# A change to a kernel

A Trainium2 kernel in Tile for eight cores. Each change is traced through the code before it is run; then its result is given, and at the end why.

## The inputs

From the reference program:

~~~python
D_MODEL = 1024
BATCH = 1
SEQ = 512
DEPTH = 2
HEAD_DIM = 64
ROPE_THETA = 10000.0
NORM_EPS = 1e-6
D_FF = 4 * D_MODEL
Q_BLOCK = 128
A_HEADS = D_MODEL // (2 * HEAD_DIM)
IDX_HEADS = 4
DSA_TOPK = 256
B_HEADS = D_MODEL // (2 * HEAD_DIM)
B_KV_GROUPS = 2
CMP_BLOCK = 32
CMP_STRIDE = 16
CMP_HIDDEN = 256
SLC_BLOCK = 64
SLC_TOPN = 16
WINDOW = 512
C_HEADS = D_MODEL // (2 * HEAD_DIM)
EVEN_SPLITS = (A_HEADS * HEAD_DIM, HEAD_DIM, HEAD_DIM, IDX_HEADS * HEAD_DIM, HEAD_DIM, IDX_HEADS, B_HEADS * HEAD_DIM, 6 * B_KV_GROUPS * HEAD_DIM, 3 * B_HEADS)
EVEN_IN = sum(EVEN_SPLITS)
EVEN_MIX = (A_HEADS + B_HEADS) * HEAD_DIM
ODD_MIX = C_HEADS * 2 * HEAD_DIM
ODD_IN = 3 * ODD_MIX
kernel_name = 'hybrid_dsa_nsa_diffattn_trunk'
_drawn_inputs = setup_float32
def setup_float32(seed: int = 0) -> dict:
    key = jax.random.key(0)
    ks = jax.random.split(key, 16)
    ne = (DEPTH + 1) // 2
    no = DEPTH // 2
    def nrm(k, shape, fan_in):
        return jax.random.normal(k, shape, jnp.float32) * (fan_in ** -0.5)
    def gain(k, shape):
        return 1.0 + 0.05 * jax.random.normal(k, shape, jnp.float32)
    return {
        'x': jax.random.normal(ks[0], (BATCH, SEQ, D_MODEL), jnp.float32),
        'mix_norm_g': gain(ks[1], (DEPTH, D_MODEL)),
        'mlp_norm_g': gain(ks[2], (DEPTH, D_MODEL)),
        'even_w_in': nrm(ks[3], (ne, D_MODEL, EVEN_IN), D_MODEL),
        'even_cmp_pe': 0.02 * jax.random.normal(ks[4], (ne, 2, CMP_BLOCK, HEAD_DIM), jnp.float32),
        'even_cmp_w1': nrm(ks[5], (ne, 2, CMP_BLOCK * HEAD_DIM, CMP_HIDDEN), CMP_BLOCK * HEAD_DIM),
        'even_cmp_w2': nrm(ks[6], (ne, 2, CMP_HIDDEN, HEAD_DIM), CMP_HIDDEN),
        'even_w_out': nrm(ks[7], (ne, EVEN_MIX, D_MODEL), EVEN_MIX),
        'odd_w_in': nrm(ks[8], (no, D_MODEL, ODD_IN), D_MODEL),
        'odd_lambda': 0.1 * jax.random.normal(ks[9], (no, 4, HEAD_DIM), jnp.float32),
        'odd_subln_g': gain(ks[10], (no, 2 * HEAD_DIM)),
        'odd_w_out': nrm(ks[11], (no, ODD_MIX, D_MODEL), ODD_MIX),
        'mlp_w_up': nrm(ks[12], (DEPTH, D_MODEL, D_FF), D_MODEL),
        'mlp_w_down': nrm(ks[13], (DEPTH, D_FF, D_MODEL), D_FF),
        'final_norm_g': gain(ks[14], (D_MODEL,)),
    }
def setup_float32(seed=0):
    import zlib
    import numpy as np
    out = dict(_drawn_inputs(seed))
    spreads = {}
    factors = {'even_cmp_pe': 8.0, 'odd_lambda': 8.0}
    for name, (base, spread) in spreads.items():
        noise = np.random.default_rng([zlib.crc32(name.encode()), seed]).standard_normal(out[name].shape)
        drawn = base * np.exp(spread * noise) if base else spread * noise
        out[name] = jnp.asarray(drawn.astype(out[name].dtype))
    for name, factor in factors.items():
        out[name] = (out[name] * factor).astype(out[name].dtype)
    return out
def setup_inputs():
    return {k: jnp.asarray(v).astype(jnp.bfloat16) for k, v in setup_float32(0).items()}
~~~

## The kernel

This version passes the check below. Parts that the changes do not touch are left out, as marked.

~~~python
import math
import numpy as np
import concourse.bass as bass
from concourse import mybir
from concourse.kernels.custom_comms import mesh
F32 = mybir.dt.float32
BF = mybir.dt.bfloat16
ALU = mybir.AluOpType
ACTF = mybir.ActivationFunctionType
AXL = mybir.AxisListType
AX = ("core_a", "core_b", "hbm")
GROUPS = [list(range(8))]
BIG = 1.0e30
EPS = 1e-6
LAMBDA_INIT = 0.8 - 0.6 * math.exp(-0.3)
def DBG(tc, name, ap):
    pass
def input_shard_spec():
    return {
        "x": (None, AX, None),
        "mlp_w_up": (None, None, AX),
        "mlp_w_down": (None, AX, None),
    }
def _tables():
# ... lines 25 to 33 left out
    ident = np.eye(128, dtype=np.float32)
    shared = np.concatenate([cosT, sinT], axis=1).astype(np.float32)
    core = np.zeros((8, 128, 416), np.float32)
    cmask = np.zeros((8, 128, 512), np.float32)
# ... lines 38 to 61 left out
    bft[:, 7] = bft[:, 1] + bft[:, 6]
    return shared, core, cmask.astype(ml_dtypes.bfloat16), bft.astype(ml_dtypes.bfloat16)
def kernel(tc, ins, outs):
    from contextlib import ExitStack
    with ExitStack() as es:
        _body(tc, ins, outs[0], es)
def _body(tc, ins, out, es):
    nc = tc.nc
    pool = es.enter_context(tc.sbuf_pool(name="main", bufs=1))
    tmp = es.enter_context(tc.sbuf_pool(name="tmp", bufs=2))
    psp = es.enter_context(tc.psum_pool(name="psum", bufs=8))
    V, S, T, P = nc.vector, nc.scalar, nc.tensor, nc.gpsimd
    def sb(shape, dt, name, tag=None):
        return pool.tile(shape, dt, name=name, tag=tag or name)
    def tt(shape, dt, name, bufs=2):
        return tmp.tile(shape, dt, name=name, tag=name, bufs=bufs)
    def ps():
        return psp.tile([128, 512], F32, name="ps", tag="ps")
    def psb():
        return psp.tile([128, 1024], BF, name="psb", tag="ps")
# ... lines 82 to 92 left out
    nc.scalar.dma_start(out=bft[:, 0:1, :], in_=bft_d[:, 0:1, :])
    ident, e2a, ones, rperm, tri, sel, e2b, e2s = (bft[:, i, :] for i in range(8))
    E2 = (e2a, e2b)
    w_in = ins["even_w_in"][0].rearrange("(k p) c -> p k c", p=128)
    chunks = [(512, 964), (1476, 1988), (1988, 2268), (964, 1476), (0, 512)]
    wch = [sb([128, 8, b - a], BF, f"w{i}") for i, (a, b) in enumerate(chunks)]
    def load_half(i, hk):
        a, b = chunks[i]
        nc.sync.dma_start(out=wch[i][:, hk : hk + 7 : 2, :], in_=w_in[:, hk : hk + 7 : 2, a:b])
    def load_chunk(i):
        load_half(i, 0)
        load_half(i, 1)
# ... lines 105 to 116 left out
    cm = sb([128, 512], BF, "cm")
    shared = sb([128, 1024], F32, "shared")
    pe = sb([32, 128], BF, "pe")
    cw1 = sb([128, 2, 16, 256], BF, "cw1")
# ... lines 121 to 125 left out
    def hold(dst, src):
        P.tensor_copy(out=dst, in_=src)
    def load_mlp(l, src):
        u = sb([128, 8, 512], BF, f"up{l}", "w1" if l else None)
        dn = sb([128, 4, 1024], BF, f"down{l}", "w3" if l else None)
        ups.append(u)
        downs.append(dn)
        hold(u[0:1, 0, 0:1], src)
        hold(dn[0:1, 0, 0:1], src)
        nc.sync.dma_start(out=u[:], in_=ins["mlp_w_up"][l].rearrange("(k p) f -> p k f", p=128))
        nc.sync.dma_start(out=dn[:], in_=ins["mlp_w_down"][l].rearrange("(k p) f -> p k f", p=128))
    def loads_after_ag2(src):
# ... lines 138 to 149 left out
        hold(gain[0:1, 0:1], src)
        for i, (nm, l) in enumerate((("mlp_norm_g", 0), ("mix_norm_g", 1), ("mlp_norm_g", 1), ("final_norm_g", None))):
            gsrc = ins[nm][l] if l is not None else ins[nm][:]
            nc.sync.dma_start(out=gain[i * 8 : i * 8 + 8, :], in_=gsrc.rearrange("(c p) -> c p", p=128))
        wo0_src = ins["even_w_out"][0].rearrange("(b g j d) c -> b g d j c", b=2, g=2, j=4)
# ... lines 155 to 159 left out
    def loads_mid(src):
# ... lines 161 to 168 left out
        nc.sync.dma_start(out=slg[:], in_=ins["odd_subln_g"][0].rearrange("(p o) -> p o", o=1))
        hold(shared[0:1, 0:1], src)
        nc.sync.dma_start(out=shared[:], in_=shared_d[:])
        return wqkv
    def loads_late(src):
        wo1 = sb([128, 8, 1024], BF, "wo1", "cw1")
        hold(wo1[0:1, 0, 0:1], src)
        nc.sync.dma_start(out=wo1[:], in_=ins["odd_w_out"][0].rearrange("(k p) c -> p k c", p=128))
        return wo1
    epst = sb([128, 1], F32, "epst")
    V.memset(epst[:], EPS)
    onet = sb([128, 1], F32, "onet")
    V.memset(onet[:], 1.0)
    wz = sb([128, 512], BF, "wz")
    V.memset(wz[:], 1.0)
    def warm(n):
        p_ = ps()
        for _ in range(n):
            T.matmul(p_[:], wz[:, 0:128], wz[:], start=True, stop=True)
    e2f = sb([128, 128], F32, "e2f")
    P.tensor_copy(out=e2f[:], in_=e2s)
    warm(8)
    pg = psb()
    T.transpose(pg[:, 0:8], gain0[:], ident[0:8, 0:8])
    gT0 = sb([128, 8], F32, "gT0")
    V.tensor_copy(out=gT0[:], in_=pg[:, 0:8])
    px = psb()
    for c in range(8):
        T.transpose(px[:, c * 64 : c * 64 + 64], xr[0:64, c * 128 : c * 128 + 128], ident[0:64, 0:64])
    xg = sb([128, 8, 64], BF, "xg")
    V.tensor_tensor(xg[:], px[:, 0:512].rearrange("p (c t) -> p c t", c=8), gT0[:].unsqueeze(2).to_broadcast([128, 8, 64]), op=ALU.mult)
    xsq = pool.tile([128, 1024], BF, name="xsq", tag="uall0", bufs=1)
    rs = sb([128, 1], F32, "rs0")
    S.activation(xsq[:], xr[:], ACTF.Square, accum_out=rs[:])
    S.activation(rs[:], rs[:], ACTF.Ln, bias=epst[:], scale=1.0 / 1024)
    S.activation(rs[:], rs[:], ACTF.Exp, scale=-0.5)
    csr = sb([128, 2, 2, 64], F32, "csr")
    for i in range(2):
        V.tensor_scalar(csr[:, i].rearrange("p a b -> p (a b)"), core[:, 288:416], rs[:], 0.125 if i else 1.0, op0=ALU.mult, op1=ALU.mult)
    xT = sb([128, 8, 64], BF, "xT")
    V.tensor_copy(out=xT[:].rearrange("p c t -> p (c t)"), in_=px[:, 0:512])
    class Stats:
        def __init__(self):
            self.sq = tt([128, 8, 64], BF, "nsq", 1)
        def sqr(self, a, b, src):
            S.activation(self.sq[:, a:b, :], src, ACTF.Square)
        def sums(self, rows=False):
            pn = ps()
            for c in range(8):
                if rows:
                    T.matmul(pn[0:64, 0:1], self.sq[:, c, :], ones[:, 0:1], start=(c == 0), stop=(c == 7))
                else:
                    T.matmul(pn[:, 0:64], ones, self.sq[:, c, :], start=(c == 0), stop=(c == 7))
            self.pn = pn
            self.view = (slice(0, 64), slice(0, 1)) if rows else (slice(0, 128), slice(0, 64))
        def rstd(self):
            v = self.view
            ln = tt([128, 64], F32, "nln", 1)
            S.activation(ln[v], self.pn[v], ACTF.Ln, bias=epst[v[0], :], scale=1.0 / 1024)
            rs = tt([128, 64], F32, "nrs", 1)
            S.activation(rs[v], ln[v], ACTF.Exp, scale=-0.5)
            return rs
        def rvar(self):
            v = self.view
            vm = tt([128, 64], F32, "nvm", 1)
            V.tensor_scalar(vm[v], self.pn[v], 1.0 / 1024, EPS, op0=ALU.mult, op1=ALU.add)
            r2_ = tt([128, 64], F32, "nr2", 1)
            V.reciprocal(r2_[v], vm[v])
            return vm, r2_
    def gains(gi, a, b):
        return gT[:, gi * 8 - 8 + a : gi * 8 - 8 + b].unsqueeze(2).to_broadcast([128, b - a, 64])
    def proj_mm(ci):
        w = wch[ci]
        n = w.shape[2]
        p_ = ps()
        for k in range(4):
            for h_ in range(2):
                T.matmul(p_[h_ * 64 : h_ * 64 + 64, 0:n], xg[:, 2 * k + h_, :], w[:, 2 * k + h_, :], start=(k == 0), stop=(k == 3), skip_group_check=True)
        return p_
    st64 = e2s[:, 0:64]
    h64 = lambda a: a.rearrange("t (h d) -> t h d", d=64)
    def rope_rows(t, srcv, sc_i):
        n = srcv.shape[1]
        V.tensor_tensor(t[0], srcv, csr[:, sc_i, 0, :].unsqueeze(1).to_broadcast([128, n, 64]), op=ALU.mult)
        V.tensor_tensor(
            t[1].rearrange("p h (s d) -> p h s d", s=2),
            srcv.rearrange("p h (s d) -> p h s d", s=2)[:, :, ::-1, :],
            csr[:, sc_i, 1, :].rearrange("p (s d) -> p s d", s=2).unsqueeze(1).to_broadcast([128, n, 2, 32]),
            op=ALU.mult,
        )
    def tr(dst, pieces, rhs):
        for i, a in enumerate(pieces):
            T.matmul(dst, a, rhs, start=(i == 0), stop=(i == len(pieces) - 1), skip_group_check=True)
    p1 = proj_mm(0)
    p1h = h64(p1[:, 0:448])
    tk = sb([128, 2, 2, 64], BF, "tk")
    rope_rows([tk[:, 0], tk[:, 1]], p1h[:, 0:7:6, :], 0)
    r1 = sb([128, 64], BF, "r1")
    S.activation(r1[:], p1[:, 64:128], ACTF.Copy, scale=rs[:])
    wif = sb([128, 4], F32, "wif")
    S.activation(wif[:], p1[:, 448:452], ACTF.Copy, scale=rs[:])
    tq = sb([128, 2, 2, 2, 64], BF, "tq")
    for a in range(2):
# ... lines 272 to 279 left out
    V.tensor_copy(out=tb1[:, 1:3, :].rearrange("p a b -> p (a b)"), in_=pA[:, 0:128])
    S.copy(tb1[0:64, 0, :], pB[0:64, 0:64])
    kt1 = sb([128, 8, 192], BF, "kt1")
    mesh.tile_mesh_allgather_device(tc, kt1[:], tb1[:].rearrange("p a b -> p (a b)"), "R p f -> S p R f", replica_groups=GROUPS, stream="s0")
    hold(wch[3][0:1, 0, 0:1], tb1[0:1, 1, 0:1])
    hold(wch[3][0:1, 1, 0:1], tb1[0:1, 1, 0:1])
# ... lines 286 to 289 left out
    for i in range(2):
        tr(pA[:, i * 64 : i * 64 + 64], [tq[:, 0, i].rearrange("p a d -> p (a d)"), tq[:, 1, i].rearrange("p a d -> p (a d)")], st64)
    S.copy(qiT[:].rearrange("p a b -> p (a b)"), pA[:, 0:128])
    p2 = proj_mm(1)
    p2h = h64(p2[:])
# ... lines 295 to 298 left out
    r2 = sb([128, 2, 128], BF, "r2")
    S.activation(r2[:], p2[:].rearrange("p (a b c) -> p a b c", a=2, b=2)[:, :, 1, :], ACTF.Copy, scale=rs[:])
    p3 = proj_mm(2)
    p3h = h64(p3[:, 0:128])
    tw_ = sb([128, 2, 2, 64], BF, "twr")
    rope_rows([tw_[:, 0], tw_[:, 1]], p3h, 0)
    r3 = sb([128, 128], BF, "r3")
    S.activation(r3[:], p3[:, 128:256], ACTF.Copy, scale=rs[:])
    gbf = sb([128, 24], F32, "gbf")
    S.activation(gbf[:], p3[:, 256:280], ACTF.Copy, scale=rs[:])
    tb2 = sb([128, 6, 64], BF, "tb2")
    pA, pB = ps(), ps()
    fl = lambda t, i: t[:, i].rearrange("p h d -> p (h d)")
    for s in range(2):
        ss = slice(s * 64, s * 64 + 64)
        rsel = sel[:, s * 32 : s * 32 + 32]
        for g in range(2):
# ... lines 316 to 321 left out
    V.tensor_copy(out=tb2[:, 0:3, :].rearrange("p a b -> p (a b)"), in_=pA[:, 0:192])
    S.copy(tb2[:, 3:6, :].rearrange("p a b -> p (a b)"), pB[:, 0:192])
    kt2 = sb([128, 8, 384], BF, "kt2")
    mesh.tile_mesh_allgather_device(tc, kt2[:], tb2[:].rearrange("p a b -> p (a b)"), "R p f -> S p R f", replica_groups=GROUPS, stream="s1")
    loads_after_ag2(tb2[0:1, 0, 0:1])
    ET = mybir.EngineType
    region = tc.manual_schedule(engines={ET.PE, ET.Activation, ET.DVE, ET.Pool})
    region.__enter__()
    pw = ps()
    T.matmul(pw[:, 0:4], e2f[:], wif[:], start=True, stop=True)
    wi = sb([128, 4], F32, "wi")
    V.tensor_copy(out=wi[:], in_=pw[:, 0:4])
    KI = kt1[:, :, 64:128]
    KA = kt1[:, :, 128:192]
    acc = sb([128, 256], F32, "acc")
    pi = [ps(), ps()]
    rl = [tt([128, 512], F32, "rl") for _ in range(2)]
    for i in range(2):
        for a in range(2):
            for hf in range(2):
                T.matmul(
                    pi[a][hf * 64 : hf * 64 + 64, i * 256 : i * 256 + 256],
                    qiT[a * 64 : a * 64 + 64, i, :],
                    KI[a * 64 : a * 64 + 64, hf * 4 : hf * 4 + 4, :],
                    start=True,
                    stop=True,
                )
    prev = core[:, 0:256]
    for a in range(2):
        S.activation(rl[a][:], pi[a][:], ACTF.Relu)
        for i in range(2):
            h = 2 * a + i
            V.scalar_tensor_tensor(acc[:], rl[a][:, i * 256 : i * 256 + 256], wi[:, h : h + 1], prev, op0=ALU.mult, op1=ALU.add)
            prev = acc[:]
    srt = sb([128, 128], F32, "srt")
# ... lines 357 to 359 left out
    def topk_rounds():
        cur = acc
        for r in range(16):
            V.max(srt[:, r * 8 : r * 8 + 8], cur[:])
            yield
            if r < 15:
                V.match_replace(wk[:], srt[:, r * 8 : r * 8 + 8], cur[:], -3.0e38)
                cur = wk
                yield
    rounds = topk_rounds()
    def step(n):
        for _ in range(n):
            next(rounds, None)
    def q_rope(ci):
        p_ = proj_mm(ci)
        ph = h64(p_[:])
        t = tt([128, 2, 4, 2, 64], BF, "tqr", 1)
        return p_, ph, t
    def q_rope_g(ph, t, g):
        rope_rows([t[:, 0, :, g, :], t[:, 1, :, g, :]], ph[:, g * 4 : g * 4 + 4, :], 1)
    def q_out(t):
        pA = ps()
        for j in range(4):
            tr(pA[:, j * 64 : j * 64 + 64], [t[:, i, j].rearrange("p g d -> p (g d)") for i in range(2)], st64)
        return pA
    def q_out_cp(pA, name):
        q = sb([128, 4, 64], BF, name)
        S.copy(q[:].rearrange("p a b -> p (a b)"), pA[:, 0:256])
        return q
    def vtile(src, np_, width):
        p_ = ps()
        for k in range(8):
            T.matmul(p_[(k % 2) * 64 : (k % 2) * 64 + 64, (k // 2) * width : (k // 2) * width + width], src(k), ident[0:np_, 0:width], start=True, stop=True)
        return p_
    def vtile_cp(p_, width, name):
        v = sb([128, 4, width], BF, name)
        S.copy(v[:].rearrange("p a b -> p (a b)"), p_[:, 0 : 4 * width])
        return v
    oT = sb([128, 8, 64], BF, "oT")
    class Att:
        def __init__(self, qt, KT, mask, vfun, gidx, po, first, last, dve_copy=()):
            self.a = (qt, KT, mask, vfun, gidx, po, first, last, dve_copy)
            self.PT = tt([128, 4, 2, 4, 64], BF, "PT")
            self.den = tt([128, 4], F32, "den")
            self.rc = tt([128, 4], F32, "rc")
            self.P, self.s, self.dg, self.t = {}, {}, {}, {}
        def qk(self, j):
            qt, KT = self.a[0:2]
            s_ = ps()
            for g in range(2):
                gs = slice(g * 64, g * 64 + 64)
                T.matmul(s_[gs, :], qt[gs, j, :], KT[gs], start=True, stop=False, skip_group_check=True)
            self.s[j] = s_
        def mask(self, j):
            self.a[2](self.s[j])
        def soft(self, j):
            s_ = self.s[j]
            nm = tt([128, 1], F32, "nm", 4)
            V.tensor_reduce(nm[:], s_[:], axis=AXL.X, op=ALU.max, negate=True)
            p_ = tt([128, 512], BF, "P", 5)
            S.activation(p_[:], s_[:], ACTF.Exp, bias=nm[:], accum_out=self.den[:, j : j + 1])
            self.P[j] = p_
        def diag(self, j):
            gidx = self.a[4]
            rc = self.rc[:, j : j + 1]
            V.reciprocal(rc, self.den[:, j : j + 1])
            dg = tt([128, 128], BF, "dg", 4)
            if gidx is not None:
                P.tensor_scalar(dg[:], ident, rc, gate[:, j, gidx : gidx + 1], op0=ALU.mult, op1=ALU.mult)
            else:
                V.tensor_scalar_mul(dg[:], ident, rc)
            self.dg[j] = dg
        def turn(self, j):
            t_ = ps()
            for k in range(4):
                T.matmul(t_[:, k * 128 : k * 128 + 128], self.P[j][:, k * 128 : k * 128 + 128], self.dg[j][:], start=True, stop=True)
            self.t[j] = t_
        def turn_copy(self, j):
            dst = self.PT[:, :, :, j, :]
            src = self.t[j][:].rearrange("p (k g q) -> p k g q", k=4, g=2)
            if j in self.a[8]:
                V.tensor_copy(out=dst, in_=src)
            else:
                S.copy(dst, src)
        def pv(self):
            vfun, po, first, last = self.a[3], self.a[5], self.a[6], self.a[7]
            for k in range(4):
                for g in range(2):
                    T.matmul(
                        po[g * 64 : g * 64 + 64, 0:256],
                        vfun(k, g),
                        self.PT[:, k, g, :, :],
                        start=(first and k == 0),
                        stop=(last and k == 3),
                        skip_group_check=True,
                    )
    def causal(s_):
        T.matmul(s_[:], ident, cm[:], start=False, stop=True, skip_group_check=True)
    pqb, phb, tqb = q_rope(3)
    pw = ps()
    T.matmul(pw[:, 0:24], e2f[:], gbf[:], start=True, stop=True)
    ge = sb([128, 12], F32, "ge")
    for g in range(2):
        gs = slice(g * 64, g * 64 + 64)
        S.activation(ge[gs, :], pw[gs, g * 12 : g * 12 + 12], ACTF.Exp, scale=-1.0)
    q_rope_g(phb, tqb, 0)
# ... lines 466 to 472 left out
    VT = {}
    po = ps()
    aS = Att(qbT, kt2[:, :, 0:64], causal, lambda k, g: VT["vs"][:, k, g * 64 : g * 64 + 64], 1, po, True, False)
    aW = Att(qbT, kt2[:, :, 64:128], causal, lambda k, g: VT["vw"][:, k, g * 64 : g * 64 + 64], 2, po, False, False)
    X = sb([128, 2, 3, 256], BF, "X")
    P.memset(X[:, :, 2, :], 0.0)
# ... lines 479 to 483 left out
    def c_pe():
        pp = psb()
        T.transpose(pp[:, 0:32], pe[:], ident[0:32, 0:32])
        return pp
    def c_pe_cp(pp):
        for kv in range(2):
            S.copy(X[:, kv, 2, 0:16], pp[:, kv * 16 : kv * 16 + 16])
    def c_up(kv):
        r = []
# ... lines 493 to 504 left out
    def c_up_cp(kv, r):
        for f in range(2):
            bias = tt([128, 1], F32, "cb", 4)
            S.copy(bias[:], r[f][:, 62:63])
            S.activation(hx[:, kv, f, :], r[f][:, 0:62], ACTF.Identity, bias=bias[:])
        S.activation(g2[:, kv * 124 : kv * 124 + 124], hx[:, kv].rearrange("p b c -> p (b c)"), ACTF.Square)
# ... lines 511 to 513 left out
    GK = -C0 * 0.044715
    def c_gelu_a(kv):
        hxf = hx[:, kv].rearrange("p b c -> p (b c)")
        gg = g2[:, kv * 124 : kv * 124 + 124]
        P.tensor_scalar_add(gg, gg, 1.0 / 0.044715)
        P.tensor_tensor(gg, gg, hxf, op=ALU.mult)
        P.tensor_scalar_max(gg, gg, 40.0 / GK)
    def c_gelu_b(kv):
        gg = g2[:, kv * 124 : kv * 124 + 124]
        S.activation(gg, gg, ACTF.Exp, scale=GK)
        S.activation(gg, gg, ACTF.Ln, bias=onet[:])
        S.activation(gg, gg, ACTF.Exp, scale=-1.0)
    def c_gelu_c(kv):
        hxf = hx[:, kv].rearrange("p b c -> p (b c)")
        gg = g2[:, kv * 124 : kv * 124 + 124]
        P.tensor_tensor(gl[:, kv].rearrange("p b c d -> p (b c d)"), gg, hxf, op=ALU.mult)
    kcT = sb([128, 31], BF, "kcT")
    vcr = sb([31, 2, 64], BF, "vcr")
# ... lines 532 to 537 left out
    def c_kv():
        pk = ps()
        for g in range(2):
            for f in range(2):
                T.matmul(pk[g * 64 : g * 64 + 64, 0:31], cw2[:, 0, f, :], gl[:, 0, f, g, :], start=(f == 0), stop=(f == 1))
        pv = ps()
        for g in range(2):
            for f in range(2):
                T.matmul(pv[0:31, g * 64 : g * 64 + 64], gl[:, 1, f, g, :], cw2[:, 1, f, :], start=(f == 0), stop=(f == 1))
        S.copy(kcT[:], pk[:, 0:31])
        S.copy(vcr[:].rearrange("p a b -> p (a b)"), pv[0:31, 0:128])
    def c_pc():
        pc = ps()
        for j in range(4):
            for g in range(2):
                gs = slice(g * 64, g * 64 + 64)
                T.matmul(pc[gs, j * 32 : j * 32 + 31], qbT[gs, j, :], kcT[gs, :], start=True, stop=True)
        return pc
    def c_soft1(pc):
        V.tensor_tensor(
            sc[:, :, 0:31],
            pc[:, 0:128].rearrange("p (j n) -> p j n", j=4)[:, :, 0:31],
            core[:, 256:287].unsqueeze(1).to_broadcast([128, 4, 31]),
            op=ALU.add,
        )
# ... lines 563 to 566 left out
        yield
        V.tensor_tensor(sc[:, :, 0:31], sc[:, :, 0:31], mx[:].unsqueeze(2).to_broadcast([128, 4, 31]), op=ALU.subtract)
        S.activation(ec[:], sc[:, :, 0:31], ACTF.Exp)
    def c_soft2():
        V.tensor_reduce(dc[:], ec[:], axis=AXL.X, op=ALU.add)
        yield
        V.tensor_scalar_max(dc[:], dc[:], 1e-30)
        yield
        V.reciprocal(dc[:], dc[:])
        yield
        V.tensor_tensor(dc[:], dc[:], gate[:, :, 0], op=ALU.mult)
        yield
        V.tensor_tensor(pcb[:], ec[:], dc[:].unsqueeze(2).to_broadcast([128, 4, 31]), op=ALU.mult)
        yield
    def c_pt():
        ptp = psb()
        for j in range(4):
            T.transpose(ptp[0:31, j * 128 : j * 128 + 128], pcb[:, j, :], ident)
        return ptp
    def c_pt_cp(ptp):
        S.copy(ptc[:], ptp[0:31, 0:512].rearrange("p (j g q) -> p g j q", j=4, g=2))
    def c_pv():
        for g in range(2):
            T.matmul(po[g * 64 : g * 64 + 64, 0:256], vcr[:, g, :], ptc[:, g, :, :], start=False, stop=True, skip_group_check=True)
    def c_out():
        S.copy(oT[:, 4:8, :].rearrange("p a b -> p (a b)"), po[:, 0:256])
    def out_proj_part(oin, w, p_, ks):
        for c in range(8):
            for k in ks:
                T.matmul(
                    p_[c // 4][:, (c % 4) * 64 : (c % 4) * 64 + 64], w[:, k, c * 128 : c * 128 + 128], oin[:, k, :], start=False, stop=(k == 3), skip_group_check=True
                )
    amask = sb([128, 256], BF, "amask")
    mg = sb([128, 2, 64], F32, "mg")
    def threshold_a1(R):
        V.tensor_copy(out=srv[64:128, :], in_=srt[64:128, ::-1])
        pt = R["thr"] = ps()
        T.transpose(pt[:, 0:128], srt[:], identf)
        T.transpose(pt[:, 128:256], srv[:], identf)
    def threshold_a2(R):
        V.tensor_reduce(mg[:, 0, :], R["thr"][:, 0:384].rearrange("p (h q) -> p q h", h=2)[:, 0:64, :], axis=AXL.X, op=ALU.max)
        V.tensor_copy(out=mg[:, 1, :], in_=mg[:, 0, :])
    def threshold_b1(R):
        pt2 = R["thr2"] = ps()
        T.transpose(pt2[:, 0:128], mg[:].rearrange("p a b -> p (a b)"), identf)
    def threshold_b2(R):
        thr = sb([128, 1], F32, "thr")
        V.tensor_reduce(thr[:], R["thr2"][:, 0:128], axis=AXL.X, op=ALU.min)
        yield
        V.tensor_scalar_max(thr[:], thr[:], -1.0e29)
        yield
        V.tensor_scalar(amask[:], acc[:], thr[:], -BIG, op0=ALU.is_lt, op1=ALU.mult)
    identf = sb([128, 128], F32, "identf")
    P.tensor_copy(out=identf[:], in_=ident)
    identf = identf[:]
    def dsa_mask(s_):
        for hf in range(2):
            T.matmul(s_[:, hf * 256 : hf * 256 + 256], E2[hf], amask[:], start=False, stop=True, skip_group_check=True)
    tqa = tt([128, 2, 4, 2, 64], BF, "tqr", 1)
    qrow = sb([128, 512], BF, "qrow")
    def qa_rope(g):
        srcv = h64(qrow[:])[:, g * 4 : g * 4 + 4, :]
        P.tensor_tensor(tqa[:, 0, :, g, :], srcv, csr[:, 1, 0, :].unsqueeze(1).to_broadcast([128, 4, 64]), op=ALU.mult)
        P.tensor_tensor(
            tqa[:, 1, :, g, :].rearrange("p h (s d) -> p h s d", s=2),
            srcv.rearrange("p h (s d) -> p h s d", s=2)[:, :, ::-1, :],
            csr[:, 1, 1, :].rearrange("p (s d) -> p s d", s=2).unsqueeze(1).to_broadcast([128, 4, 2, 32]),
            op=ALU.mult,
        )
    U = [(aS, j) for j in range(4)] + [(aW, j) for j in range(4)]
    aS.qk(0)
    aS.mask(0)
    R = {}
    for i in range(8):
# ... lines 641 to 651 left out
        if i >= 1:
            U[i - 1][0].diag(U[i - 1][1])
        step(3 if i % 2 == 0 else 2)
        if i >= 2:
            U[i - 2][0].turn_copy(U[i - 2][1])
        if i == 0:
            R["vs"] = vtile(lambda k: kt2[:, k, 192:256], 128, 128)
            R["va"] = vtile(lambda k: kt1[0:64, k, 0:64], 64, 64)
            R["pe"] = c_pe()
        if i == 1:
# ... lines 662 to 666 left out
        if i == 2:
            VT["vw"] = vtile_cp(R["vw"], 128, "vw")
            S.copy(qrow[:], R["qa"][:])
            qa_rope(0)
        if i == 3:
# ... lines 672 to 739 left out
    pH = [ps(), ps()]
    for hf in range(2):
        T.matmul(pH[hf][:, 0:256], ident, xT[:, hf * 4 : hf * 4 + 4, :].rearrange("p a b -> p (a b)"), start=True, stop=False, skip_group_check=True)
    out_proj_part(oT, wo0, pH, (4, 5))
    po2 = ps()
    aA.a = aA.a[:5] + (po2,) + aA.a[6:]
    aA.pv()
    gT = sb([128, 32], F32, "gT")
    pg = psb()
    T.transpose(pg[:, 0:32], gain[:], ident[0:32, 0:32])
    S.copy(oT[:, 0:4, :].rearrange("p a b -> p (a b)"), po2[:, 0:256])
    S.copy(gT[:], pg[:, 0:32])
    out_proj_part(oT, wo0, pH, (6, 7))
    out_proj_part(oT, wo0, pH, (0, 1, 2, 3))
    region.__exit__(None, None, None)
    def piece(name, q):
        return pool.tile([128, 2, 64], BF, name=f"{name}{q}", tag=f"un{q}", bufs=2)
    def gather(u, name, q):
        g_ = pool.tile([128, 8, 2, 64], BF, name=f"{name}g{q}", tag=f"uall{q}", bufs=1)
        mesh.tile_mesh_allgather_device(
            tc, g_[:].rearrange("p r c t -> p r (c t)"), u[:].rearrange("p c t -> p (c t)"), "R p f -> S p R f", replica_groups=GROUPS, stream=f"ag{q}"
        )
        return g_
    def mlp(parts, hp, var, l, name, gi, stats, on_piece, early_loads=None, keep_warm=False):
        ua = lambda c: parts[c // 2][:, :, c % 2, :]
        vm, rvar = var
        hv = pool.tile([128, 8, 64], F32, name=name + "hv", tag="hv", bufs=1)
        P.tensor_tensor(hv[:], hp[:], vm[:].unsqueeze(1).to_broadcast([128, 8, 64]), op=ALU.mult)
        rg = pool.tile([128, 8, 64], F32, name=name + "rg", tag="rg", bufs=1)
        P.tensor_tensor(rg[:], gains(gi, 0, 8), rvar[:].unsqueeze(1).to_broadcast([128, 8, 64]), op=ALU.mult)
        if early_loads:
            early_loads(hv[0:1, 0, 0:1])
        aT = pool.tile([128, 4, 512], BF, name=name + "a", tag="aT", bufs=1)
        pu = [ps() for _ in range(4)]
        for c0, c1 in ((0, 2), (2, 4), (4, 8)):
            for f in range(4):
                for c in range(c0, c1):
                    T.matmul(pu[f][:], ups[l][:, c, f * 128 : f * 128 + 128], ua(c), start=(c == 0), stop=(c == 7))
        for f in range(4):
            rl_ = tt([128, 512], F32, "rl")
            V.tensor_scalar_max(rl_[:], pu[f][:], 0.0)
            S.activation(aT[:, f, :], rl_[:], ACTF.Square)
        h = pool.tile([128, 8, 64], F32, name=name, tag="hT", bufs=2)
        ys = []
        for q in range(4):
            z = pool.tile([128, 8, 2, 64], BF, name=f"{name}z{q}", tag=f"z{q}", bufs=1)
            for c in range(2):
                cc = q * 2 + c
                nh = 2 if cc == 7 else 1
                for th in range(nh):
                    w_ = 512 // nh
                    p_ = ps()
                    for f in range(4):
                        T.matmul(p_[:, 0:w_], downs[l][:, f, cc * 128 : cc * 128 + 128], aT[:, f, th * w_ : th * w_ + w_], start=(f == 0), stop=(f == 3))
                    dst = z[:, th * 8 // nh : (th + 1) * 8 // nh, c, :]
                    srcv = p_[:, 0:w_].rearrange("p (s t) -> p s t", t=64)
                    if c % 2 == 0 or (nh == 2 and th == 1):
                        V.tensor_copy(out=dst, in_=srcv)
                    else:
                        S.copy(dst, srcv)
            y = pool.tile([128, 8, 128], BF, name=f"{name}y{q}", tag=f"y{q}", bufs=1)
            mesh.tile_mesh_alltoall_device(tc, y[:], z[:].rearrange("p s c t -> p s (c t)"), replica_groups=GROUPS, stream=f"aa{q}")
            ys.append(y)
        u = [piece(name + "u", i) for i in range(4)]
        prs = [ps() for _ in range(4)]
        cs = [slice(q * 2, q * 2 + 2) for q in range(4)]
        region = tc.manual_schedule(engines={ET.PE, ET.Activation, ET.DVE})
        region.__enter__()
        for q in range(4):
            T.matmul(prs[q][:, 0:128], identf, hv[:, cs[q], :].rearrange("p a b -> p (a b)"), start=True, stop=False)
        for q in range(4):
            pr = prs[q]
            for r in range(8):
                T.matmul(pr[:, 0:128], ident, ys[q][:, r, :], start=False, stop=(r == 7))
            prv = pr[:, 0:128].rearrange("p (a b) -> p a b", a=2)
            V.tensor_tensor(u[q][:], prv, rg[:, cs[q], :], op=ALU.mult)
            if q:
                on_piece(q - 1, u[q - 1])
            V.tensor_tensor(h[:, cs[q], :], prv, rvar[:].unsqueeze(1).to_broadcast([128, 2, 64]), op=ALU.mult)
            stats.sqr(q * 2, q * 2 + 2, h[:, cs[q], :])
        on_piece(3, u[3])
        if keep_warm:
            warm(3)
        region.__exit__(None, None, None)
        return h
    pHv = [pH[i][:, 0:256].rearrange("p (a b) -> p a b", a=4) for i in range(2)]
    parts1 = []
    for i in range(4):
        u = piece("u1", i)
        V.tensor_tensor(u[:], pHv[i // 2][:, (i % 2) * 2 : (i % 2) * 2 + 2, :], gains(1, i * 2, i * 2 + 2), op=ALU.mult)
        parts1.append(gather(u, "u1", i))
    h1 = pool.tile([128, 8, 64], F32, name="h1", tag="hT", bufs=2)
    st1 = Stats()
    for i in range(2):
        V.tensor_copy(out=h1[:, i * 4 : i * 4 + 4, :], in_=pHv[i])
        st1.sqr(i * 4, i * 4 + 4, h1[:, i * 4 : i * 4 + 4, :])
    st1.sums()
    rv1 = st1.rvar()
    lp = sb([128, 2, 64], F32, "lp")
    P.tensor_tensor(lp[:], lamt[:, 0:4:2, :], lamt[:, 1:4:2, :], op=ALU.mult)
    ls = sb([128, 2], F32, "ls")
    V.tensor_reduce(ls[:], lp[:], axis=AXL.X, op=ALU.add)
    le = sb([128, 2], F32, "le")
    S.activation(le[:], ls[:], ACTF.Exp)
    nlam = sb([128, 1], F32, "nlam")
    V.tensor_tensor(nlam[:], le[:, 1:2], le[:, 0:1], op=ALU.subtract)
    V.tensor_scalar_add(nlam[:], nlam[:], -LAMBDA_INIT)
    slgs = sb([128, 1], F32, "slgs")
    V.tensor_scalar_mul(slgs[:], slg[:], 1.0 - LAMBDA_INIT)
    st2 = Stats()
    wo1 = []
    parts2 = []
    h2 = mlp(parts1, h1, rv1, 0, "h2", 2, st2, lambda i, u: parts2.append(gather(u, "u2", i)), lambda src: wo1.append(loads_late(src)), True)
    DBG(tc, "oT", oT[:])
    DBG(tc, "h2", h2[:])
    region = tc.manual_schedule(engines={ET.PE, ET.Activation, ET.DVE})
    region.__enter__()
    ropeb = sb([128, 4, 512], BF, "ropeb", "w2")
    ropet = sb([128, 2, 2, 512], BF, "ropet", "kt2")
    ppt = sb([128, 2, 4, 512], BF, "ppt", "w4")
    def qk_mm(i, p_, c0, c1):
        for c in range(c0, c1):
            T.matmul(p_[:], wqkv[:, c, i * 128 : i * 128 + 128], parts2[c // 2][:, :, c % 2, :], start=(c == 0), stop=(c == 7))
    def raw_cp(p_, i):
        raw = ropeb[:, i, :]
        S.mul(raw, p_[:], 0.125 if i == 0 else 1.0)
        return raw
    def perm(raw):
        p_ = ps()
        T.matmul(p_[:], rperm, raw, start=True, stop=True)
        return p_
    def sw_cp(p_, i):
        S.copy(ropeb[:, 2 + i, :], p_[:])
        return ropeb[:, 2 + i, :]
    def rope_full(raw, sw, i, stage):
        t1, t2 = ropet[:, i, 0, :], ropet[:, i, 1, :]
        if stage == 0:
            V.tensor_tensor(t1, raw, cosF, op=ALU.mult)
            return
        V.tensor_tensor(t2, sw, sinF, op=ALU.mult)
        q_ = sb([128, 512], BF, f"qk{i}")
        V.tensor_tensor(q_[:], t1, t2, op=ALU.add)
        return q_
    vL = sb([128, 4, 128], BF, "vL")
    pk_ = ps()
    qk_mm(1, pk_, 0, 2)
    st2.sums()
    rs2 = st2.rstd()
    rsA = sb([128, 8, 64], F32, "rsA", "kt1")
    mesh.tile_mesh_allgather_device(tc, rsA[:], rs2[:], "R p f -> S p R f", replica_groups=GROUPS, stream="rs")
    rsAf = rsA[:].rearrange("p a b -> p (a b)")
    qk_mm(1, pk_, 2, 8)
    rawk = raw_cp(pk_, 1)
    pq_ = ps()
    qk_mm(0, pq_, 0, 8)
    rawq = raw_cp(pq_, 0)
    csT = sb([128, 2, 512], BF, "csT")
    V.tensor_tensor(csT[:, 0, :], shared[:, 0:512], rsAf, op=ALU.mult)
    V.tensor_tensor(csT[:, 1, :], shared[:, 512:1024], rsAf, op=ALU.mult)
    cosF, sinF = csT[:, 0, :], csT[:, 1, :]
    prk = perm(rawk)
    swk = sw_cp(prk, 1)
    pv = ps()
    def v_mm(c):
        for r in range(8):
            T.matmul(
                pv[(r % 2) * 64 : (r % 2) * 64 + 64, (r // 2) * 128 : (r // 2) * 128 + 128],
                parts2[c // 2][:, r, c % 2, :],
                wqkv[:, c, 256:384],
                start=(c == 0 and r < 2),
                stop=(c == 7),
                skip_group_check=True,
            )
    v_mm(0)
    prq = perm(rawq)
    swq = sw_cp(prq, 0)
    rope_full(rawk, swk, 1, 0)
    rope_full(rawq, swq, 0, 0)
    kk = rope_full(rawk, swk, 1, 1)
    qq = rope_full(rawq, swq, 0, 1)
    load_mlp(1, kk[0:1, 0:1])
    for c in range(1, 5):
        v_mm(c)
    on = sb([128, 512], BF, "on")
    dden = sb([128, 4, 2], F32, "dden")
    drc = sb([128, 4, 2], F32, "drc")
    PP, SS, DG, TU, AT, PO, LN = {}, {}, {}, {}, {}, {}, {}
    def s_bank(qt, c):
        if qt == 0:
            return SS[1, c][0], 256
        return ps(), 0
    def sc1(qt, c):
        n = (qt + 1) * 128
        cs = slice(c * 64, c * 64 + 64)
        s_, o = s_bank(qt, c)
        SS[qt, c] = (s_, o)
        T.matmul(s_[:, o : o + n], qq[cs, qt * 128 : qt * 128 + 128], kk[cs, 0:n], start=True, stop=False, skip_group_check=True)
        T.matmul(s_[:, o + n - 128 : o + n], ident, tri, start=False, stop=True, skip_group_check=True)
    def sm1(qt, c):
        n = (qt + 1) * 128
        s_, o = SS[qt, c]
        nm = tt([128, 1], F32, "nm", 4)
        V.tensor_reduce(nm[:], s_[:, o : o + n], axis=AXL.X, op=ALU.max, negate=True)
        p_ = ppt[:, c, qt, 0:n]
        S.activation(p_, s_[:, o : o + n], ACTF.Exp, bias=nm[:], accum_out=dden[:, qt, c : c + 1])
        PP[qt, c] = p_
    def dg1(qt):
        V.reciprocal(drc[:, qt, :], dden[:, qt, :])
        for c in range(2):
            dg = tt([128, 128], BF, "dg1", 8)
            if c:
                E = P if qt > 1 else V
                E.tensor_scalar(dg[:], ident, drc[:, qt, 1:2], nlam[:], op0=ALU.mult, op1=ALU.mult)
            else:
                V.tensor_scalar_mul(dg[:], ident, drc[:, qt, 0:1])
            DG[qt, c] = dg
    def tu1(qt):
        p_ = ps()
        for k in range(qt + 1):
            for c in range(2):
                T.matmul(p_[:, k * 128 : k * 128 + 128], PP[qt, c][:, k * 128 : k * 128 + 128], DG[qt, c][:], start=(c == 0), stop=(c == 1))
        TU[qt] = p_
    def at1(qt, eng):
        n = (qt + 1) * 128
        at = tt([128, 512], BF, "dat")
        if eng is V:
            V.tensor_copy(out=at[:, 0:n], in_=TU[qt][:, 0:n])
        else:
            S.copy(at[:, 0:n], TU[qt][:, 0:n])
        AT[qt] = at
    def po1(qt):
        if qt // 2 not in PO:
            PO[qt // 2] = ps()
        p_ = PO[qt // 2]
        o = (qt % 2) * 128
        for k in range(qt + 1):
            T.matmul(p_[:, o : o + 128], vL[:, k, :], AT[qt][:, k * 128 : k * 128 + 128], start=(k == 0), stop=(k == qt), skip_group_check=True)
    def sq1(g):
        sqo = tt([128, 256], BF, "dsq", 1)
        S.activation(sqo[:], PO[g][:, 0:256], ACTF.Square)
        LN[g] = sqo
    def on1(g):
        T.matmul(PO[g][:, 256:512], ones, LN[g][:], start=True, stop=True, skip_group_check=True)
    def rs1(g):
        l_ = tt([128, 256], F32, "dln", 2)
        S.activation(l_[:], PO[g][:, 256:512], ACTF.Ln, bias=epst[:], scale=1.0 / 128)
        return l_
    def rs1b(g, l_):
        S.activation(l_[:], l_[:], ACTF.Exp, scale=-0.5)
        V.scalar_tensor_tensor(on[:, g * 256 : g * 256 + 256], PO[g][:, 0:256], slgs[:], l_[:], op0=ALU.mult, op1=ALU.mult)
    for c in range(2):
        sc1(3, c)
    for c in range(2):
        sc1(2, c)
    for qt in (1, 0):
        for c in range(2):
            sc1(qt, c)
    prs = ps()
    for k in range(4):
        T.matmul(prs[:, k : k + 1], rsAf[0:1, k * 128 : k * 128 + 128], onet[0:1, :], start=True, stop=True)
    rsc = sb([128, 4], F32, "rsc")
    for c in range(5, 8):
        v_mm(c)
    sm1(3, 0)
    sm1(3, 1)
    sm1(2, 0)
    sm1(2, 1)
    sm1(1, 0)
    dg1(3)
    sm1(1, 1)
    S.copy(rsc[:], prs[:, 0:4])
    sm1(0, 0)
    sm1(0, 1)
    tu1(3)
    dg1(2)
    V.tensor_tensor(vL[:], pv[:].rearrange("p (k d) -> p k d", k=4), rsc[:].unsqueeze(2).to_broadcast([128, 4, 128]), op=ALU.mult)
    at1(3, S)
    tu1(2)
    po1(3)
    dg1(1)
    at1(2, V)
    tu1(1)
    dg1(0)
    po1(2)
    at1(1, S)
    sq1(1)
    tu1(0)
    on1(1)
    at1(0, V)
    po1(1)
    l1 = rs1(1)
    po1(0)
    sq1(0)
    on1(0)
    rs1b(1, l1)
    rs1b(0, rs1(0))
    region.__exit__(None, None, None)
    oT1 = sb([128, 8, 64], BF, "oT1")
    mesh.tile_mesh_alltoall_device(tc, oT1[:], on[:].rearrange("p (s t) -> p s t", s=8), replica_groups=GROUPS, stream="oa")
    st3 = Stats()
    h3 = pool.tile([128, 8, 64], F32, name="h3", tag="hT", bufs=2)
    parts3 = []
    u3 = [piece("u3", i) for i in range(4)]
    for q in range(4):
        p_ = ps()
        cs = slice(q * 2, q * 2 + 2)
        for c in range(2):
            for k in range(8):
                cc = q * 2 + c
                T.matmul(p_[:, c * 64 : c * 64 + 64], wo1[0][:, k, cc * 128 : cc * 128 + 128], oT1[:, k, :], start=(k == 0), stop=(k == 7))
        V.tensor_tensor(h3[:, cs, :], p_[:, 0:128].rearrange("p (a b) -> p a b", a=2), h2[:, cs, :], op=ALU.add)
        V.tensor_tensor(u3[q][:], h3[:, cs, :], gains(3, q * 2, q * 2 + 2), op=ALU.mult)
        parts3.append(gather(u3[q], "u3", q))
        st3.sqr(q * 2, q * 2 + 2, h3[:, cs, :])
    st3.sums()
    rv3 = st3.rvar()
    DBG(tc, "h3", h3[:])
    st4 = Stats()
    u4 = []
    pf = [psb(), psb()]
    def final_tr(q, u):
        u4.append(u)
        for c in range(q * 2, q * 2 + 2):
            T.transpose(pf[c // 4][0:64, (c % 4) * 128 : (c % 4) * 128 + 128], u[:, c % 2, :], ident)
    h4 = mlp(parts3, h3, rv3, 1, "h4", 4, st4, final_tr)
    DBG(tc, "h4", h4[:])
    fa_ = sb([64, 2, 8, 512], BF, "fa", "wo0")
    st4.sums(True)
    rsf = st4.rstd()
    outv = out[0].rearrange("(r p) c -> p r c", p=64)
    for i in range(2):
        fr = sb([64, 512], BF, f"fr{i}", f"z{i}")
        if i == 0:
            S.activation(fr[:], pf[i][0:64, 0:512], ACTF.Copy, scale=rsf[0:64, 0:1])
        else:
            V.tensor_scalar_mul(fr[:], pf[i][0:64, 0:512], rsf[0:64, 0:1])
        fa = fa_[:, i]
# ... lines 1077 to 1079 left out
~~~

## The check

Each version is built for the chip and then run in the instruction-level simulator with its race detector on. The run must end, and the outputs must be finite and agree with the reference within bounds. A version can fail by a data race, a semaphore race, a deadlock, NaN or inf, wrong values, a read of memory that it has not written, or a refusal by the build. The simulator fills memory that was never written with NaN and refuses most reads of bytes that still belong to an earlier tile. Tile gives a tile its slot at its first write; tiles of one tag take their slots in the order in which the code first writes them, while other ready work may be reordered; a deadlock over slots is found when the kernel is built. The race detector takes semaphore waits and drains, with what follows from them, as order. Queue order serves between TensorE's matmuls and transposes, except in the row-tile case below; on another engine it does not order a compute instruction's write after an earlier compute instruction's read, whatever the distance. It also counts as data races, when nothing orders them, two engines on one PSUM bank and 32-partition quadrant, reads included; two matmuls from different row tiles of one tiling mode into one bank and quadrant; and two Pool instructions in which different Q7 cores both read or both write the same 16 partitions, the cores being counted from each operand's start partition. A wait on an engine's compute instruction covers its earlier compute instructions. Most reads of SBUF or PSUM bytes last written under another tensor's name are refused, padding included.

## Change 1, to the kernel above

~~~diff
--- before.py
+++ after.py
@@ -212,29 +212,32 @@
             self.sq = tt([128, 8, 64], BF, "nsq", 1)
         def sqr(self, a, b, src):
             S.activation(self.sq[:, a:b, :], src, ACTF.Square)
-        def sums(self, rows=False):
+        def sums(self, rows=False, both=False):
             pn = ps()
             for c in range(8):
                 if rows:
                     T.matmul(pn[0:64, 0:1], self.sq[:, c, :], ones[:, 0:1], start=(c == 0), stop=(c == 7))
                 else:
                     T.matmul(pn[:, 0:64], ones, self.sq[:, c, :], start=(c == 0), stop=(c == 7))
+            for c in range(8 if both else 0):
+                for hf in range(2):
+                    T.matmul(pn[hf * 64 : hf * 64 + 64, 64:65], self.sq[:, c, :], ones[:, 0:1], start=(c == 0), stop=(c == 7), skip_group_check=True)
             self.pn = pn
-            self.view = (slice(0, 64), slice(0, 1)) if rows else (slice(0, 128), slice(0, 64))
+            self.view = (slice(0, 64), slice(0, 1)) if rows else (slice(0, 128), slice(0, 65 if both else 64))
         def rstd(self):
             v = self.view
-            ln = tt([128, 64], F32, "nln", 1)
+            ln = tt([128, 65], F32, "nln", 1)
             S.activation(ln[v], self.pn[v], ACTF.Ln, bias=epst[v[0], :], scale=1.0 / 1024)
-            rs = tt([128, 64], F32, "nrs", 1)
+            rs = tt([128, 65], F32, "nrs", 1)
             S.activation(rs[v], ln[v], ACTF.Exp, scale=-0.5)
             return rs
         def rvar(self):
             v = self.view
-            vm = tt([128, 64], F32, "nvm", 1)
+            vm = tt([128, 65], F32, "nvm", 1)
             V.tensor_scalar(vm[v], self.pn[v], 1.0 / 1024, EPS, op0=ALU.mult, op1=ALU.add)
-            r2_ = tt([128, 64], F32, "nr2", 1)
+            r2_ = tt([128, 65], F32, "nr2", 1)
             V.reciprocal(r2_[v], vm[v])
-            return vm, r2_
+            return vm[:, 0:64], r2_[:, 0:64]
     def gains(gi, a, b):
         return gT[:, gi * 8 - 8 + a : gi * 8 - 8 + b].unsqueeze(2).to_broadcast([128, b - a, 64])
     def proj_mm(ci):
@@ -764,9 +767,9 @@
         ua = lambda c: parts[c // 2][:, :, c % 2, :]
         vm, rvar = var
         hv = pool.tile([128, 8, 64], F32, name=name + "hv", tag="hv", bufs=1)
-        P.tensor_tensor(hv[:], hp[:], vm[:].unsqueeze(1).to_broadcast([128, 8, 64]), op=ALU.mult)
+        P.tensor_tensor(hv[:], hp[:], vm.unsqueeze(1).to_broadcast([128, 8, 64]), op=ALU.mult)
         rg = pool.tile([128, 8, 64], F32, name=name + "rg", tag="rg", bufs=1)
-        P.tensor_tensor(rg[:], gains(gi, 0, 8), rvar[:].unsqueeze(1).to_broadcast([128, 8, 64]), op=ALU.mult)
+        P.tensor_tensor(rg[:], gains(gi, 0, 8), rvar.unsqueeze(1).to_broadcast([128, 8, 64]), op=ALU.mult)
         if early_loads:
             early_loads(hv[0:1, 0, 0:1])
         aT = pool.tile([128, 4, 512], BF, name=name + "a", tag="aT", bufs=1)
@@ -815,7 +818,7 @@
             V.tensor_tensor(u[q][:], prv, rg[:, cs[q], :], op=ALU.mult)
             if q:
                 on_piece(q - 1, u[q - 1])
-            V.tensor_tensor(h[:, cs[q], :], prv, rvar[:].unsqueeze(1).to_broadcast([128, 2, 64]), op=ALU.mult)
+            V.tensor_tensor(h[:, cs[q], :], prv, rvar.unsqueeze(1).to_broadcast([128, 2, 64]), op=ALU.mult)
             stats.sqr(q * 2, q * 2 + 2, h[:, cs[q], :])
         on_piece(3, u[3])
         if keep_warm:
@@ -852,7 +855,7 @@
     h2 = mlp(parts1, h1, rv1, 0, "h2", 2, st2, lambda i, u: parts2.append(gather(u, "u2", i)), lambda src: wo1.append(loads_late(src)), True)
     DBG(tc, "oT", oT[:])
     DBG(tc, "h2", h2[:])
-    region = tc.manual_schedule(engines={ET.PE, ET.Activation, ET.DVE})
+    region = tc.manual_schedule(engines={ET.PE, ET.Activation, ET.DVE, ET.Pool})
     region.__enter__()
     ropeb = sb([128, 4, 512], BF, "ropeb", "w2")
     ropet = sb([128, 2, 2, 512], BF, "ropet", "kt2")
@@ -880,22 +883,27 @@
         q_ = sb([128, 512], BF, f"qk{i}")
         V.tensor_tensor(q_[:], t1, t2, op=ALU.add)
         return q_
-    vL = sb([128, 4, 128], BF, "vL")
+    vL = sb([128, 4, 128], BF, "vL", "X")
     pk_ = ps()
     qk_mm(1, pk_, 0, 2)
-    st2.sums()
+    st2.sums(both=True)
     rs2 = st2.rstd()
-    rsA = sb([128, 8, 64], F32, "rsA", "kt1")
+    rsA = sb([128, 8, 65], F32, "rsA", "kt1")
     mesh.tile_mesh_allgather_device(tc, rsA[:], rs2[:], "R p f -> S p R f", replica_groups=GROUPS, stream="rs")
-    rsAf = rsA[:].rearrange("p a b -> p (a b)")
+    rsAf = rsA[:, :, 0:64]
     qk_mm(1, pk_, 2, 8)
     rawk = raw_cp(pk_, 1)
     pq_ = ps()
     qk_mm(0, pq_, 0, 8)
     rawq = raw_cp(pq_, 0)
     csT = sb([128, 2, 512], BF, "csT")
-    V.tensor_tensor(csT[:, 0, :], shared[:, 0:512], rsAf, op=ALU.mult)
-    V.tensor_tensor(csT[:, 1, :], shared[:, 512:1024], rsAf, op=ALU.mult)
+    for i in range(2):
+        V.tensor_tensor(
+            csT[:, i, :].rearrange("p (r t) -> p r t", r=8), shared[:, i * 512 : i * 512 + 512].rearrange("p (r t) -> p r t", r=8), rsAf, op=ALU.mult
+        )
+    rsc = sb([128, 4], F32, "rsc")
+    for hf in range(2):
+        P.tensor_copy(out=rsc[hf * 64 : hf * 64 + 64, :], in_=rsA[hf * 64 : hf * 64 + 64, hf:8:2, 64])
     cosF, sinF = csT[:, 0, :], csT[:, 1, :]
     prk = perm(rawk)
     swk = sw_cp(prk, 1)
@@ -918,9 +926,9 @@
     kk = rope_full(rawk, swk, 1, 1)
     qq = rope_full(rawq, swq, 0, 1)
     load_mlp(1, kk[0:1, 0:1])
-    for c in range(1, 5):
+    for c in range(1, 8):
         v_mm(c)
-    on = sb([128, 512], BF, "on")
+    on = sb([128, 512], BF, "on", "qrow")
     dden = sb([128, 4, 2], F32, "dden")
     drc = sb([128, 4, 2], F32, "drc")
     PP, SS, DG, TU, AT, PO, LN = {}, {}, {}, {}, {}, {}, {}
@@ -938,7 +946,7 @@
     def sm1(qt, c):
         n = (qt + 1) * 128
         s_, o = SS[qt, c]
-        nm = tt([128, 1], F32, "nm", 4)
+        nm = tt([128, 1], F32, "nm1", 8)
         V.tensor_reduce(nm[:], s_[:, o : o + n], axis=AXL.X, op=ALU.max, negate=True)
         p_ = ppt[:, c, qt, 0:n]
         S.activation(p_, s_[:, o : o + n], ACTF.Exp, bias=nm[:], accum_out=dden[:, qt, c : c + 1])
@@ -994,12 +1002,6 @@
     for qt in (1, 0):
         for c in range(2):
             sc1(qt, c)
-    prs = ps()
-    for k in range(4):
-        T.matmul(prs[:, k : k + 1], rsAf[0:1, k * 128 : k * 128 + 128], onet[0:1, :], start=True, stop=True)
-    rsc = sb([128, 4], F32, "rsc")
-    for c in range(5, 8):
-        v_mm(c)
     sm1(3, 0)
     sm1(3, 1)
     sm1(2, 0)
@@ -1007,17 +1009,16 @@
     sm1(1, 0)
     dg1(3)
     sm1(1, 1)
-    S.copy(rsc[:], prs[:, 0:4])
     sm1(0, 0)
     sm1(0, 1)
     tu1(3)
     dg1(2)
     V.tensor_tensor(vL[:], pv[:].rearrange("p (k d) -> p k d", k=4), rsc[:].unsqueeze(2).to_broadcast([128, 4, 128]), op=ALU.mult)
-    at1(3, S)
+    at1(3, V)
     tu1(2)
     po1(3)
     dg1(1)
-    at1(2, V)
+    at1(2, S)
     tu1(1)
     dg1(0)
     po1(2)
~~~

### Trace

1. The hunks in order.
 - `sums(both)`: sixteen extra matmuls into column 64 of the `pn` bank; `view` widens to 65 columns.
 - `rstd`/`rvar`: tags nln, nrs, nvm and nr2 grow from 64 to 65 columns; `rvar` returns access patterns.
 - `mlp`: `vm` and `rvar` lose `[:]`.
 - The attention region adds Pool to its manual engines.
 - `vL` takes tag "X"; `rsA` is [128,8,65] on "kt1"; `rsAf` is a strided 3-D view; `csT` is written through 3-D views.
 - `rsc` is written by two Pool copies, at partitions 0:64 and 64:128.
 - `v_mm` runs 1..7 in one loop; `on` takes tag "qrow"; `nm` becomes "nm1" with 8 buffers.
 - `prs`, its four matmuls and `S.copy(rsc...)` go; `at1(3)` and `at1(2)` swap engines.

2. Can the new `start` flags spoil columns 0:64? The `ones` group ends at c=7. Then c=0, hf=0 writes `pn[0:64, 64:65]` with start, and hf=1 writes `pn[64:128, 64:65]` with start. The Trainium skill's PSUM page says that such a matmul clears bits, not data, over the bank and the quadrants written. Columns 0:64 take no further accumulation, so their sums stay. hf=0 owns quadrants 0 and 1, hf=1 owns 2 and 3, so neither clears the other's bits between c=1 and c=7. Both use all 128 contraction rows, hence one row tile, and differ only in column tile. Each result is `sq[:, c, :].T @ ones[:, 0:1]`, the token sum, in both halves.

3. Is every byte that the gather reads written? `rs[v]` covers 128 partitions by 65 columns, and `ln[v]` and `pn[v]` likewise. `rs2[:]` is therefore full, and `rsA[:]` is its eight-rank gather: 8·65·4 = 2080 bytes, against `kt1`'s 8·192·2 = 3072. For `st1` and `st3`, `rvar` writes columns 0:64 and returns only 0:64. `st4.sums(True)` keeps its [0:64, 0:1] view. The returned values are access patterns, so `vm.unsqueeze(1)` has the same form as `vm[:].unsqueeze(1)`.

4. Are the values right? The removed code put `rsAf[k*128+p]` into `rsc[p,k]`, that is, rank 2k + p//64 and token p%64. The new copy takes `rsA[p, hf:8:2, 64]`: for hf=0 ranks 0,2,4,6; for hf=1 ranks 1,3,5,7; column 64 at partition p holds token p%64. Both sides are [64,4]. For p=70, k=3 both give rank 7, token 6. `csT` multiplies [128,8,64] by [128,8,64]; 8·64 = 512 matches `shared`. The values agree.

5. Do the retagged tiles collide? `vL` needs 1024 bytes in X's 3072, and `on` is [128,512] BF like `qrow`. The first-region work on X and `qrow` precedes these writes in the code, and the slot is given at the first write after release. `vL` is written whole before `po1`; `on` is written by g=1 and g=0 halves before the all-to-all. "nm1" has eight buffers for eight `sm1` calls, adding little.

6. Does PSUM or queue order block? With `pv` and six score banks (`sc1(0,c)` shares those of qt=1), seven slots are live; `tu1(3)` takes the eighth. `tu1(2)` needs one back: `sm1(3,*)` has freed score banks without waiting for `tu1(2)`. Removing `prs` takes one bank out. `v_mm(5..7)` read `parts2[2]` and `parts2[3]`, already read by `qk_mm(1, pk_, 2, 8)`. `at1(3, V)` follows the `vL` multiply on DVE and waits only for `tu1(3)`. `at1(2, S)` waits for `tu1(2)`, whose `dg1(2)` is earlier on DVE and Pool. "dat" has two buffers, and `at1(1)` needs `po1(3)`, which PE reaches earlier. Nothing closes a cycle.

7. What is now on Pool in the region? Its compute instructions, in code order: `P.tensor_copy` hf=0, `P.tensor_copy` hf=1, the two `hold`s of `load_mlp(1, ...)` on partition 0, then `E.tensor_scalar(dg[:], ident, drc[:, qt, 1:2], nlam[:], ...)` for qt=3 and qt=2, since `E = P if qt > 1`. Operands are all SBUF, so they are legal for Pool. The holds need kk, which does not wait on later Pool work, so no deadlock appears here.

8. How do the Q7 cores fall? The check counts cores from each operand's start partition. hf=0 starts at 0: cores 0..3 on partitions 0..63. hf=1 starts at 64: core 0 on 64..79, core 1 on 80..95, core 2 on 96..111, core 3 on 112..127, for `rsA` reads and `rsc` writes alike. The two copies touch disjoint partitions, and the holds use core 0 on partition 0. Neither conflicts with hf=1.

9. What about `dg1(3)`? Its Pool `tensor_scalar` covers partitions 0..127 from 0, so core 4 reads and writes 64..79, where hf=1 had core 0. Different cores read the same 16 partitions and write the same 16 partitions in two Pool instructions, which is the case that the check counts as a data race unless ordered. The Trainium skill's GPSIMD page states that consecutive Pool instructions are no barrier between Q7 cores and that a wait on completion is needed when the later one reads what a different core wrote.

10. Is there such a wait? `dg1(3)` waits for `drc` from DVE, which follows `dden` from ScalarE, which follows scores from PE, which follow `qq` and `kk` from DVE, which follow `csT` and `rsA`. That chain orders `rsA`'s arrival, not the copy's end. The only reader of `rsc` is the `vL` multiply on DVE, which stands after `dg1(3)` and after `dg1(2)`. The loads wait on the holds, which would cover the earlier copies, but nothing before `dg1(3)` reads `up1` or `down1`. "dg1" has eight buffers for eight tiles, so no slot wait helps. `nlam` is written before the region. Manual order fixes the issue order only. No printed line orders the copy's completion before `dg1(3)`.

11. Do earlier full-width Pool instructions meet hf=1 too? `hv` and `rg` put core 4 on partitions 64..79. But DVE waits on `rg` for `u[q]`, the later `h` pieces feed `sqr`, then `sums`, `rstd` and the gather, and the copy waits for `rsA`. That side is ordered. After the `vL` multiply the second `mlp` depends on `rsc` and is ordered as well.

12. Weighing. Sums, values, tags, slots and queue order close on printed lines. What stays open is the Pool copy at start partition 64 against `dg1(3)` and `dg1(2)`, which rests on program structure rather than on timing. If the detector restricts the rule to the same bytes, the kernel would pass, as `rsc` and `dg` are different tiles; the stated rule speaks of partitions and includes reads. The expectation is a data race between Pool instructions.

Verdict before the run: it fails with a data race (chance of passing: 30 in 100).

### Result

The version passed the check.

## Why change 1 passed

A near version was refused by the build:

~~~text
ValueError: Not enough space for pool "tmp" with 29.25 kb per partition, max_allocated=0 in MemoryType.SB. There was 28.90625 kb per partition left
Pool allocated at kernel.py:85
~~~

From that version to this one:

~~~diff
--- before.py
+++ after.py
@@ -884,5 +884,5 @@
         V.tensor_tensor(q_[:], t1, t2, op=ALU.add)
         return q_
-    vL = sb([128, 4, 128], BF, "vL")
+    vL = sb([128, 4, 128], BF, "vL", "X")
     pk_ = ps()
     qk_mm(1, pk_, 0, 2)
@@ -929,5 +929,5 @@
     for c in range(1, 8):
         v_mm(c)
-    on = sb([128, 512], BF, "on")
+    on = sb([128, 512], BF, "on", "qrow")
     dden = sb([128, 4, 2], F32, "dden")
     drc = sb([128, 4, 2], F32, "drc")
~~~

The tightest printed place is SBUF space. `ln`, `rs`, `vm` and `r2_` grow from 256 to 260 bytes, which pads to 288 if a slot is a multiple of 32 bytes per partition, and `"nm1", 8` adds eight such slots: 4·32 + 8·32 = 384 bytes.

The near version's message says that "tmp" needs 29.25 kb where 28.90625 was left, 352 bytes too much. That fits 32 bytes of slack before the change. `vL` and `on` are 1024 bytes each. With tags "X" and "qrow" they take no slots of their own; X holds 3072 bytes and `qrow` 1024, so both fit. Either retag alone would free enough by this count (not run).

The values hold because `pn[..., 64:65]` repeats the token sums in both halves, and `rsA[hf * 64 : hf * 64 + 64, hf:8:2, 64]` picks rank 2k + hf, as the removed matmuls did.

The copy started at partition 64 and the Pool `E.tensor_scalar` of `dg1(3)` use different Q7 cores on partitions 64 to 127. The run reported no race, but no printed line names the wait or shows why. The GPSIMD page's hazard, a read of what a different core wrote, remains real on trn2, but `dg1(3)` does not read `rsc`, so this pair is not that case.

The trace in hindsight. Step 12 went wrong: it turned step 10's "No printed line orders the copy's completion before `dg1(3)`" into a race. Step 9's account of the cores, and of what the check counts unless ordered, stands. What was assumed is that Tile, which generates the semaphores itself, leaves this Pool pair without a wait, and that the detector counts the pair. The check's wording, which speaks of partitions, supports the second; the first was not established. The printed code gives the cores (copy hf=1: core 0 on 64 to 79; `dg1(3)`: core 4) but no semaphores, so it supported a suspicion only, as step 12 half admitted. The pass refutes the forecast without saying which assumption failed.

Step 5 called the growth from "nm1" "adding little" and never named what the retags are for. Against the near version's message, the counted 384 bytes of "tmp" growth exceeds the room by 352. The shapes and buffer counts gave that growth, and 2048 bytes freed, before the run; the remaining room was not printed.

The recount of steps 2 to 4 and the seven live banks of step 6 stands.

To carry over. When a change adds buffers and columns in one pool and retags tiles in another, count padded slot growth against bytes freed. Treat a missing explicit wait between two Pool instructions under Tile as an open question, since its semaphores are not in the source.
